# Transformer block with attention, pooled mixing and a gated feed-forward network

A Trainium2 kernel in Tile, and a series of changes to it. Each change is traced through the code, then its result is given.

The kernel keeps fp32 operands as float32r high and low parts, such as the pages made by `split`, and `mm3` adds three products of them into a PSUM bank. Attention runs in four calls of `attend`, each taking eight jobs of two heads by four query blocks; between the steps of a job, `attend` draws steps from a generator `fill` that traces projections or output products. The output projection takes chunks 4 to 7 as seven block products whose operand sums, made on GpSimd in a `quarters` tile, pass through the DRAM tiles `sumd`, while chunks 0 to 3 are plain products. Raw pages, pages and value tiles share slots by tag, such as `"wr"`, `"hi"`, `"vc"` and `"oh"`. Tile derives every semaphore from the tile accesses, so what the author must get right is the order in which the code writes tiles of one tag and the release of each slot.

## The inputs

The reference program's inputs, by name, type and shape:

~~~text
x: float32 [1, 1024, 1024]
norm1_g: float32 [1, 1024]
w_in: float32 [1, 1024, 2056]
b_forget: float32 [1, 8]
w_pool: float32 [1, 4, 128, 128]
pool_scale: float32 [1, 512]
w_out: float32 [1, 1024, 1024]
norm2_g: float32 [1, 1024]
w_gate: float32 [1, 1024, 2816]
w_up: float32 [1, 1024, 2816]
w_down: float32 [1, 2816, 1024]
final_g: float32 [1024]
~~~

## The kernel

This version passes the check below. Parts that the changes do not touch are left out, as marked.

~~~python
from contextlib import ExitStack, contextmanager
import concourse.bass as bass
import concourse.tile as tile
from concourse import mybir
from concourse.masks import make_identity
from concourse._compat import with_exitstack
F32 = mybir.dt.float32
R = mybir.dt.float32r
AF = mybir.ActivationFunctionType
ALU = mybir.AluOpType
PSUM = bass.MemoryType.PSUM
DRAM = bass.MemoryType.DRAM
P = 128
S = 1024
D = 1024
NT = S // P
ND = D // P
H = 8
HD = 64
NPAIR = H // 2
AW = H * HD
F0 = 3 * AW
U0 = F0 + H
WINDOWS = (2, 4, 8, 16)
HALO = 16
D_FF = 2816
NF = D_FF // P
NG = NF // 2
EPS = 1e-6
BIG = 1e38
AUG = 4
VW = 4 * HD
PAIR = (2, 3, 0, 1)
V_FIRST, V_THEN = 2 * AW + VW, 2 * AW
def f32(ap):
    return ap.bitcast(F32)
# ... lines 37 to 53 left out
):
    nc = tc.nc
    xf, of = x[0], out[0]
    def pool(name, side="left", **kw):
        g = tc.tile_pool(name=name, bufs=1, side=side, reuse_waits="tile", **kw)
        return g
    const = ctx.enter_context(pool("const"))
    stat = ctx.enter_context(pool("stat", "right"))
    stat.tile([P, 24], F32, name="edge_right")
    ident = const.tile([P, P], F32, name="ident")
    wmask = const.tile([P, S], F32, name="wmask")
    dram = ctx.enter_context(tc.tile_pool(name="dram", bufs=1, space=DRAM))
# ... lines 66 to 68 left out
    def psum_pool(name):
        if ps_pool[0] is not None:
            ps_pool[0].__exit__(None, None, None)
        if name:
            ps_pool[0] = pool(name, space=PSUM)
            ps_pool[1] = ps_pool[0].__enter__()
    def bank(name, tag, bufs, n=1):
        shape = [P, 512] if n == 1 else [P, n, 512]
        return ps_pool[1].tile(shape, F32, tag=tag, bufs=bufs, name=name)
    neg_half = const.tile([P, 1], F32, name="neg_half")
    half_set = nc.vector.memset(neg_half, -0.5)
    first = const.tile([P, 1], F32, name="first")
# ... lines 81 to 92 left out
    rcount = const.tile([P, HALO], F32, name="rcount")
    for t in range(HALO):
        nc.gpsimd.memset(rcount[:, t : t + 1], 1.0 / (t + 1))
    pscale = const.tile([P, len(WINDOWS)], F32, name="pscale")
    const.tile([P, 56], F32, name="edge_left")
    mixd = dram.tile([ND, P, S], F32, name="mixd")
    augd = dram.tile([H, 2 * AUG, S], F32, name="augd")
    mark = {}
    def split(hi, lo, src, eng=nc.vector):
        mark["hi"] = nc.scalar.activation(out=hi, in_=src, func=AF.Copy)
        return eng.tensor_tensor(out=lo, in0=src, in1=f32(hi), op=ALU.subtract)
    def inv_rms(pl, ss, name):
        ms = pl.tile([P, 1], F32, tag="ms", bufs=4, name=f"ms_{name}")
        nc.gpsimd.tensor_scalar(
            out=ms, in0=ss, scalar1=1.0 / D, scalar2=EPS, op0=ALU.mult, op1=ALU.add
        )
        rstd = pl.tile([P, 1], F32, tag="rstd", bufs=4, name=f"rstd_{name}")
        mark["rstd"] = nc.gpsimd.tensor_tensor(out=rstd, in0=ms, in1=neg_half, op=ALU.pow)
        return rstd
    def rms_rows(pl, src, gb, dst, name, spare=False, junk=None):
        ss = pl.tile([P, 1], F32, tag="ss", bufs=4, name=f"ss_{name}")
# ... lines 114 to 118 left out
        else:
            return nc.vector.scalar_tensor_tensor(
                out=dst, in0=src, scalar=rstd, in1=gb, op0=ALU.mult, op1=ALU.mult
            )
    def turn_half(src, hi, lo, tt, name, tag, a):
        sl = slice(tt * P, (tt + 1) * P)
        z = bank(f"tr{a}_{name}", *tag).rearrange("p (c t) -> p c t", t=P)
        for c in range(4):
            d0 = (4 * a + c) * P
            mark["turned"] = nc.tensor.transpose(z[:, c, :], src[:, d0 : d0 + P], ident)
        cs = slice(4 * a, 4 * a + 4)
        high = nc.scalar.activation(out=hi[:, cs, sl], in_=z, func=AF.Copy)
        low = nc.vector.tensor_tensor(out=lo[:, cs, sl], in0=z, in1=f32(hi[:, cs, sl]), op=ALU.subtract)
        return high, low
    def transpose_split(src, hi, lo, tt, name, tag):
        return [turn_half(src, hi, lo, tt, name, tag, a)[0] for a in range(2)][0]
    def mm3(ps, lh, ll, rh, rl, start, stop, read_open=False):
        kw = dict(skip_group_check=read_open)
        nc.tensor.matmul(ps, lh, rh, start=start, stop=False, **kw)
        nc.tensor.matmul(ps, lh, rl, start=False, stop=False, **kw)
        mark["mm"] = nc.tensor.matmul(ps, ll, rh, start=False, stop=stop, **kw)
    def wsplit(pl, src, name, tags=("wh", "wl"), nb=2, eng=nc.vector):
        wr = wpool.tile([P, 1024], F32, tag="wr", bufs=2, name=f"r_{name}")
        dst = wr if len(src.shape) == 2 else wr.rearrange("p (c e) -> p c e", e=src.shape[2])
        nc.sync.dma_start(out=dst, in_=src)
        if len(tags) == 1:
            both = pl.tile([P, 2, 1024], R, tag=tags[0], bufs=nb, name=f"hl_{name}")
            wh, wl = both[:, 0, :], both[:, 1, :]
        else:
            wh = pl.tile([P, 1024], R, tag=tags[0], bufs=nb, name=f"h_{name}")
            wl = pl.tile([P, 1024], R, tag=tags[1], bufs=nb, name=f"l_{name}")
        split(wh, wl, wr, eng)
        return wh, wl
    def page_tiles(to, name):
        pl, tags, nb = to[0], to[1] if len(to) > 1 else ("wh", "wl"), to[2] if len(to) > 2 else 2
        if len(tags) == 1:
            both = pl.tile([P, 2, 1024], R, tag=tags[0], bufs=nb, name=f"hl_{name}")
            return both[:, 0, :], both[:, 1, :]
        return tuple(pl.tile([P, 1024], R, tag=t, bufs=nb, name=f"{x}_{name}") for x, t in zip("hl", tags))
    def chunk(wt, e):
        return wt.rearrange("p (c e) -> p c e", e=e)
# ... lines 160 to 162 left out
    hTh = hpool.tile([P, ND, S], R, name="hTh")
    hTl = hpool.tile([P, ND, S], R, name="hTl")
    vpool = vpool_g.__enter__()
    vt = {}
    def vtile(p):
        vt[p] = vpool.tile([P, NT, 2, 2 * HD], R, tag=("va", "vb", "vc", "va")[p], bufs=1, name=f"v{p}")
    def vsplit(ps, tt, p0):
        for k in range(2):
            src = ps[:, k * P : (k + 1) * P].rearrange("p (h e) -> p h e", e=HD)
            vh = vt[p0 + k][:, tt, :, 0:HD]
            vl = vt[p0 + k][:, tt, :, HD : 2 * HD]
            nc.scalar.activation(out=vh, in_=src, func=AF.Copy)
            nc.vector.tensor_tensor(out=vl, in0=src, in1=f32(vh), op=ALU.subtract)
    psum_pool("ps_early")
    with pool("early", "right") as ep:
        xts = {}
        def e2(name, dt=F32):
            return ep.tile([P, HALO + S], dt, tag="e2", bufs=9, name=name)
        def xload(tt):
            xts[tt] = ep.tile([P, D], F32, tag="x", bufs=4, name=f"x{tt}") if tt < 4 else e2(f"x{tt}")[:, 0:D]
            nc.sync.dma_start(out=xts[tt], in_=xf[tt * P : (tt + 1) * P, :])
        VF = VW + H
        BLANK, WARM = 5, 5
        SPREAD_ROWS = 4
        HC = ND // 2
        xload(0)
        gb = ep.tile([P, D], F32, name="g1b")
        g8, gcol = e2("g8")[0:ND, 0:P], e2("gcol")[:, 0:ND]
        nc.scalar.dma_start(out=g8, in_=norm1_g[0].rearrange("(c p) -> c p", p=P))
        wvr = ep.tile([P, ND, VF], F32, name="wvr")
        wvh = ep.tile([P, ND, VF], R, name="wvh")
        wvl = ep.tile([P, ND, VF], R, name="wvl")
        HALVES = (slice(0, 512), slice(512, D))
        def wv_load(c0, c1, q=nc.sync):
            q.dma_start(out=wvr[:, c0:c1, :], in_=w_in_r[:, c0:c1, V_FIRST : V_FIRST + VF])
        xload(1)
# ... lines 199 to 203 left out
        bfb = ep.tile([P, 2 * H], F32, name="bfb")[:, 0:H]
# ... lines 205 to 208 left out
        junk = ep.tile([P, D], mybir.dt.bfloat16, name="junk")
# ... lines 210 to 231 left out
        fl = ep.tile([P, NT, H], F32, name="fl")
        copies = []
        FIRST_ROW = (
# ... lines 235 to 238 left out
        def behind(*before):
            with ExitStack() as order:
                for ins in before:
                    order.enter_context(tc.issue_after(ins.ins))
                yield
        def wv_part(q, low):
            cs = slice(2 * q, 2 * q + 2)
            if not low:
                return nc.scalar.activation(out=wvh[:, cs, :], in_=wvr[:, cs, :], func=AF.Copy)
            return nc.gpsimd.tensor_tensor(
                out=wvl[:, cs, :], in0=wvr[:, cs, :], in1=f32(wvh[:, cs, :]), op=ALU.subtract
            )
        def spread_norm(tt, rstd):
            for hs, spread in zip(HALVES, spreads):
                ins = nc.vector.scalar_tensor_tensor(
                    out=xts[tt][:, hs], in0=xts[tt][:, hs], scalar=rstd, in1=spread, op0=ALU.mult, op1=ALU.mult
                )
            return ins
        rstds = {}
        def row_rms(tt, before=()):
            ss = ep.tile([P, 1], F32, tag="ss", bufs=4, name=f"ss_a{tt}")
            square = nc.scalar.activation(out=junk, in_=xts[tt], func=AF.Square, accum_out=ss)
            with behind(*before):
                return square, inv_rms(ep, ss, f"a{tt}")
        def first_rows():
            x0, x1 = xts[0], xts[1]
            sums = [ep.tile([P, 1], F32, tag=t, bufs=4, name=f"{t}_a0") for t in ("ss", "ms")]
# ... lines 266 to 274 left out
            rstd = ep.tile([P, 1], F32, tag="rstd", bufs=4, name="rstd_a0")
# ... lines 276 to 329 left out
        def ft(name):
            return ep.tile([P, NT, H], F32, name=name)
# ... lines 332 to 350 left out
        def decay():
# ... lines 352 to 356 left out
            def row(name, dt=F32):
                return ep.tile([P, S], dt, tag="x", bufs=4, name=name)[0:H, :]
# ... lines 359 to 375 left out
        def mix(g):
            (ph, pl), (wph, wpl) = phl[g], wps[g]
            for tb in range(2):
# ... lines 379 to 383 left out
                else:
                    mo = ap_.tile([P, 512], F32, tag="th", bufs=4, name=f"mo{g}_{tb}")
# ... lines 386 to 388 left out
        def group_project(g, mid=None):
# ... lines 390 to 392 left out
            wpr = ep.tile([P, P], F32, tag="wpr", bufs=2, name=f"wpr{g}")
            nc.sync.dma_start(out=wpr, in_=w_pool[0, g])
            wpp, nb = (ep, 2) if g > 1 else (hpool, 2)
            wps[g] = [wpp.tile([P, P], R, tag=t, bufs=nb, name=f"{t}{g}") for t in ("wph", "wpl")]
# ... lines 397 to 400 left out
            for tb in range(2):
# ... lines 402 to 406 left out
                if mid and tb == 0:
                    mid()
        def group_pool(g, eng):
            u, w = us[g], WINDOWS[g]
            prev, d = u, 1
# ... lines 412 to 434 left out
        def group_split(g, tiles):
            phl[g] = [t[:, 0:S] for t in tiles]
            split(*phl[g], pfs[g][:, 0:S])
        def early_split(g):
            group_split(g, [e2(f"ph{g}", R), e2(f"pl{g}", R)])
        pf01 = vpool.tile([P, 2, S], F32, tag="vc", bufs=1, name="pf01")
# ... lines 441 to 453 left out
    def rotate(tag, n):
        turns[tag] += 1
        return f"{tag}{turns[tag] % n}", 1
# ... lines 457 to 459 left out
    def stack(name, j):
        return ap_.tile([P, S], R, tag=f"st{j}", bufs=6, name=name)
    def project(p, between=None):
        wqk = {}
        for kind in range(2):
            c0 = kind * AW + PAIR[p] * P
            wqk[kind] = [chunk(t, P) for t in wsplit(wpool, w_in_r[:, :, c0 : c0 + P], f"qk{kind}_{p}")]
        for kind in range(2):
            if kind and between:
                between()
            wh, wl = wqk[kind]
            staged = p > 0 and kind == 1
            if staged:
                lows = wpool.tile([P, 2, 512], R, tag="wr", bufs=2, name=f"lo{kind}_{p}")
            one = [stack(f"s1_{kind}_{p}_{j}", j) for j in range(2)]
            two = [stack(f"s2_{kind}_{p}_{j}", j) for j in range(2)]
            stacks[kind, p] = one, two
            for j in range(2):
                nc.sync.dma_start(
                    out=f32(two[j][HD : HD + AUG, :]), in_=augd[2 * PAIR[p] + j, kind * AUG : (kind + 1) * AUG, :]
                )
            sc = -0.125 if kind == 0 else 1.0
            for tb in range(2):
                ts = slice(tb * 512, (tb + 1) * 512)
                ps = bank(f"qk{kind}_{p}_{tb}", "m", 2)
                for c in range(ND):
                    mm3(ps, wh[:, c, :], wl[:, c, :], hTh[:, c, ts], hTl[:, c, ts], c == 0, c == ND - 1)
                    if c < ND - 1:
                        yield
                hi = ap_.tile([P, 512], R, tag="hi", bufs=2, name=f"hi{kind}_{p}_{tb}")
                nc.scalar.activation(out=hi, in_=ps, func=AF.Copy, scale=sc)
                if staged:
                    nc.vector.scalar_tensor_tensor(
                        out=lows[:, tb, :], in0=ps, scalar=sc, in1=f32(hi), op0=ALU.mult, op1=ALU.subtract
                    )
                for j in range(2):
                    js = slice(j * HD, (j + 1) * HD)
                    upper, lower = one[j][HD : 2 * HD, ts], two[j][0:HD, ts]
                    nc.sync.dma_start(out=f32(one[j][0:HD, ts]), in_=f32(hi[js, :]))
                    nc.sync.dma_start(out=f32((lower, upper)[kind]), in_=f32(hi[js, :]))
                    low = (upper, lower)[kind]
                    if staged:
                        nc.sync.dma_start(out=f32(low), in_=f32(lows[js, tb, :]))
                    else:
                        nc.vector.scalar_tensor_tensor(
                            out=low, in0=ps[js, :], scalar=sc, in1=f32(hi[js, :]), op0=ALU.mult, op1=ALU.subtract
                        )
                yield
    def project_v23(side):
        for _ in side:
            pass
        vtile(2)
        vtile(3)
        wv = []
        for a in range(2):
            hl = wsplit(
                wpool, w_in_r[:, a * 4 : (a + 1) * 4, V_THEN : V_THEN + VW], f"v23_{a}"
            )
            wv.append([chunk(t, VW) for t in hl])
        for tt in range(NT):
            ts = slice(tt * P, (tt + 1) * P)
            ps = bank(f"v23_{tt}", "m", 2)
            for c in range(ND):
                wh, wl = wv[c // 4]
                mm3(
                    ps[:, :VW], hTh[:, c, ts], hTl[:, c, ts], wh[:, c % 4, :], wl[:, c % 4, :],
                    c == 0, c == ND - 1,
                )
                if c % 2 == 1 and c < ND - 1:
                    yield
            vsplit(ps, tt, 2)
            yield
    probs = {}
    def scores(h, i):
        p, j = divmod(h, 2)
        q1, q2 = (stacks[0, p][n][j] for n in range(2))
        k1, k2 = (stacks[1, p][n][j] for n in range(2))
        n = (i + 1) * P
        ts = slice(i * P, (i + 1) * P)
        pr = ap_.tile([P, n], F32, tag=f"pr{i}", bufs=1, name=f"p{h}_{i}")
        mn = 3e38
        pieces = -(-n // 512)
        for n0 in range(0, n, n // pieces):
            n1 = n0 + n // pieces
            z = bank(f"z{h}_{i}_{n0}", *rotate("z", 3))[:, : n1 - n0]
            nc.tensor.matmul(z, q1[:, ts], k1[:, n0:n1], start=True, stop=False)
            nc.tensor.matmul(z, q2[0 : HD + AUG, ts], k2[0 : HD + AUG, n0:n1], start=False, stop=True)
            now = ap_.tile([P, 1], F32, tag="mn", bufs=8, name=f"mn{h}_{i}_{n0}")
            nc.vector.tensor_tensor_reduce(
                out=pr[:, n0:n1], in0=z, in1=wmask[:, S - n + n0 : S - n + n1], scale=1.0, scalar=mn,
                op0=ALU.add, op1=ALU.min, accum_out=now,
            )
            mn = now
        rs = ap_.tile([P, 1], F32, tag="rs", bufs=4, name=f"rs{h}_{i}")
        nc.scalar.activation(out=pr[:, :n], in_=pr[:, :n], func=AF.Exp, scale=-1.0, bias=mn, accum_out=rs)
        rr = ap_.tile([P, 1], F32, tag="rr", bufs=4, name=f"rr{h}_{i}")
# ... lines 556 to 560 left out
    def turn(h, sb, pc):
# ... lines 562 to 571 left out
        th = ap_.tile([P, 512], R, tag="th", bufs=4, name=f"th{h}_{sb}_{pc}")
        tl = ap_.tile([P, 512], R, tag="tl", bufs=4, name=f"tl{h}_{sb}_{pc}")
# ... lines 574 to 576 left out
    def values(h, sb, po, piece):
        p, j = divmod(h, 2)
        spans, th, tl = piece
        for s, o, first in spans:
            wd = (2 - first) * P
            for part in (th, tl):
                mark["pv"] = nc.tensor.matmul(
                    po[:, first * P : 2 * P], vt[p][:, s, j, :], part[:, o : o + wd],
                    start=(s == 0 and part is th), stop=(s == 2 * sb + 1 and part is tl),
                )
    def combine(h, sb, po):
        p, j = divmod(h, 2)
        mine = slice(j * HD, (j + 1) * HD)
        other = slice((1 - j) * HD, (2 - j) * HD)
        at = ap_.tile([P, 256], F32, tag="at", bufs=2, name=f"at{h}_{sb}")
        nc.scalar.activation(out=at[mine, :], in_=po[other, 0:256], func=AF.Copy)
        nc.vector.tensor_tensor(out=at[mine, :], in0=po[mine, 0:256], in1=at[mine, :], op=ALU.add)
        nc.sync.dma_start(out=mixd[p, mine, sb * 256 : (sb + 1) * 256], in_=at[mine, :])
    NSB = NT // 2
    jobs = [(h, sb) for h in range(H) for sb in range(NSB)]
    AHEAD = {0: [], 1: [], 2: [], 3: []}
    def job_steps(n):
        h, sb = jobs[n]
        nxt = []
        for m in range(n + 1, len(jobs)):
            if m <= n + LOOK:
                nxt += [(jobs[m][0], 2 * jobs[m][1] + a) for a in range(2)]
        nxt = [t for t in nxt if t not in begun]
        begun.update(nxt)
        po = bank(f"po{h}_{sb}", "po", 1)
        steps = []
        held = []
        def tr(pc):
            held.append(turn(h, sb, pc))
        def pv(pc):
            values(h, sb, po, held[pc])
        t_steps = [[lambda pc=pc: tr(pc)] for pc in range(sb + 1)]
        for pc in range(sb + 1):
            if pc + 1 <= sb:
                t_steps[pc + 1].append(lambda pc=pc: pv(pc))
            else:
                t_steps.append([lambda pc=pc: pv(pc), lambda: combine(h, sb, po)])
        z_steps = [[lambda t=t: scores(*t)] for t in nxt]
        while t_steps or z_steps:
            if t_steps:
                steps.append(t_steps.pop(0))
            k = -(-len(z_steps) // max(1, len(t_steps)))
            for _ in range(k if t_steps else len(z_steps)):
                steps.append(z_steps.pop(0))
        return steps
    LOOK = 1
    begun = set()
    def attend(p, fill, counts, drain=True, side=iter(())):
        if p == 0:
            for t in [(0, 0), (0, 1)]:
                begun.add(t)
                scores(*t)
        done = 0
        total = sum(counts)
        for n in range(2 * NSB):
            steps = job_steps(2 * NSB * p + n)
            quota = counts[n]
            given = 0
            for k, step in enumerate(steps):
                for f in step:
                    f()
                next(side, None)
                want = quota * (k + 1) // len(steps)
                while given < want and next(fill, StopIteration) is not StopIteration:
                    given += 1
        if drain:
            for _ in fill:
                pass
    for n, _ in enumerate(project(0)):
        if n in (1, 9):
            g = 1 if n == 1 else 0
            group_split(g, [stack(f"ph{g}", 0), stack(f"pl{g}", 1)])
        if n in (7, 15):
            mix(1 if n == 7 else 0)
    def both(*gens):
        for g in gens:
            yield from g
    def page_source(kind, c):
        row = (PAIR[c] if c < NPAIR else c) * P
        return mixd[c] if kind == "mix" else w_out[0, row : row + P, :]
    sumd = {(kind, i): dram.tile([P, 4, 512], F32, name=f"sumd_{kind}{i}") for kind in ("mix", "wo") for i in range(2)}
    rounds = [("wo", 0), ("wo", 1), ("mix", 0), ("mix", 1)]
    quarters = {}
    def quarter_load(r):
        kind, i = rounds[r]
        t = quarters[r] = vpool.tile([P, 4, 512], F32, tag="vc", bufs=1, name=f"quarters{r}")
        for k in range(2):
            dst = t[:, 2 * k : 2 * k + 2, :].rearrange("p a e -> p (a e)")
            nc.sync.dma_start(out=dst, in_=page_source(kind, NPAIR + 2 * k + i))
    def quarter_sums(r):
        q0, q1, q2, q3 = (quarters[r][:, n, :] for n in range(4))
        sub, add = ALU.subtract, ALU.add
        if rounds[r][0] == "mix":
            todo = ((q3, q1, q3, add), (q1, q0, q1, sub), (q0, q3, q0, sub), (q2, q2, q0, sub))
        else:
            todo = ((q0, q1, q0, sub), (q1, q3, q1, sub), (q3, q3, q0, sub), (q2, q2, q3, sub))
        for out, in0, in1, op in todo:
            nc.gpsimd.tensor_tensor(out=out, in0=in0, in1=in1, op=op)
            yield
            yield
    def quarter_store(r):
        nc.sync.dma_start(out=sumd[rounds[r]], in_=quarters[r])
    def side_steps():
        for r in range(len(rounds)):
            quarter_load(r)
            for _ in range(3):
                yield
            yield from quarter_sums(r)
            for _ in range(2):
                yield
            quarter_store(r)
            yield
    side = side_steps()
    attend(0, project(1), [5, 4, 4, 3, 8, 6, 6, 0], side=side)
    attend(1, both(project(2), project_v23(side)), [10, 7, 6, 8, 10, 8, 12, 0], side=side)
    W, VB, VC = (wpool,), (vpool, ("vb",), 1), (vpool, ("vc",), 1)
    ST0, ST1 = (ap_, ("st0", "st0"), 6), (ap_, ("st1", "st1"), 6)
    raw_pages, operands = {}, {}
    QUARTER = dict(
        mix=dict(P1=(0, 0), P2=(1, 0), P4=(1, 1), P6=0, P7=1, P3=2, P5=3),
        wo=dict(P1=(0, 0), P2=(1, 0), P3=(1, 1), P5=0, P7=1, P4=2, P6=3),
    )
    LATE = (("wo", 2), ("mix", 2), ("wo", 3))
    def raw_page(kind, c):
        if (kind, c) in LATE:
            ts = [ap_.tile([P, 512], F32, tag="hi", bufs=2, name=f"r_{kind}{c}_{i}") for i in range(2)]
        else:
            whole = wpool.tile([P, 1024], F32, tag="wr", bufs=2, name=f"r_{kind}{c}")
            ts = [whole[:, i * 512 : (i + 1) * 512] for i in range(2)]
        raw_pages[kind, c] = ts if (kind, c) in LATE else [whole]
        if not isinstance(c, str) and (kind, c) not in LATE:
            nc.sync.dma_start(out=whole, in_=page_source(kind, c))
            return
        for i, t in enumerate(ts):
            if not isinstance(c, str):
                src = page_source(kind, c)[:, i * 512 : (i + 1) * 512]
            elif isinstance(QUARTER[kind][c], int):
                src = sumd[kind, i][:, QUARTER[kind][c], :]
            else:
                at = QUARTER[kind][c]
                src = page_source(kind, NPAIR + 2 * at[0] + i)[:, at[1] * 512 : (at[1] + 1) * 512]
            nc.sync.dma_start(out=t, in_=src)
    def split_page(kind, c, to, eng):
        hi, lo = operands[kind, c] = page_tiles(to, f"{kind}{c}")
        raws = raw_pages.pop((kind, c))
        n = 1024 // len(raws)
        for i, raw in enumerate(raws):
            split(hi[:, i * n : (i + 1) * n], lo[:, i * n : (i + 1) * n], raw, eng)
    def first_chunk():
        for kind, to in (("mix", VB), ("wo", W)):
            raw_page(kind, 0)
            split_page(kind, 0, to, nc.gpsimd)
        raw_page("mix", "P2")
    attend(2, project(3, first_chunk), [5, 2, 1, 6, 14, 7, 7, 1])
    hpool_g.__exit__(None, None, None)
    ORDER = (0, 4, 1, 5, 2, 3, 6, 7)
    xw = ctx.enter_context(pool("xw"))
    XW = (("r1", 2), ("r0", 2), ("s1", 1), ("s2", 1), ("s3", 1), ("s4", 1))
    def xw_tile(tag, name, shape=None):
        return xw.tile(list(shape or (P, dict(XW)[tag], 1024)), F32, tag=tag, bufs=1, name=name)
    def xw_rows(order, name):
        rows, left = {}, list(order)
        for tag, n in XW:
            t = xw_tile(tag, f"{name}_{tag}")
            for k in range(n):
                rows[left.pop(0)] = t[:, k, :]
        return rows
    x2 = xw_rows([tt for a in range(NT // 2) for tt in (a, a + NT // 2)], "x2")
    junk2 = xw.tile([P, D], mybir.dt.bfloat16, name="junk2")
    x2d = [dram.tile([P, D], F32, name=f"x2d{tt}") for tt in range(NT)]
    def x2_load(tt):
        nc.sync.dma_start(out=x2[tt], in_=xf[tt * P : (tt + 1) * P, :])
    op_g = pool("outp")
    op = op_g.__enter__()
    row_banks = [("m", 2)]
    row_count = [0]
    def rows2(lhs, rhs, tt, name):
        ts = slice(tt * P, (tt + 1) * P)
        for hf in range(2):
            hs = slice(hf * 512, (hf + 1) * 512)
            ps = bank(f"{name}_{tt}_{hf}", *row_banks[row_count[0] % len(row_banks)])
            row_count[0] += 1
            for n, ((lh, ll), (rh, rl)) in enumerate(zip(lhs, rhs)):
                mm3(ps, lh[:, ts], ll[:, ts], rh[:, hs], rl[:, hs], n == 0, n == len(lhs) - 1)
            nc.vector.tensor_tensor(out=x2[tt][:, hs], in0=ps, in1=x2[tt][:, hs], op=ALU.add)
            yield
    M, O = (op, ("mh", "ml")), (op, ("oh", "ol"))
    def x2_half(tt, hf):
        return x2[tt][:, hf * 512 : (hf + 1) * 512]
    def half_load(tt, hf):
        nc.sync.dma_start(out=x2_half(tt, hf), in_=xf[tt * P : (tt + 1) * P, hf * 512 : (hf + 1) * 512])
    def add_to(tt, hf, ps):
        out = x2_half(tt, hf)
        nc.vector.tensor_tensor(out=out, in0=ps, in1=out, op=ALU.add)
    def part(ps, k, c, start, stop):
        (ah, al), (bh, bl) = operands["mix", k], operands["wo", k]
        for i in range(2):
            ts, hs = slice(i * 512 + c * P, i * 512 + (c + 1) * P), slice(i * 512, (i + 1) * 512)
            mm3(ps, ah[:, ts], al[:, ts], bh[:, hs], bl[:, hs], start and i == 0, stop and i == 1, True)
    def whole(ps, tt, hf, start, stop):
        (ah, al), (bh, bl) = operands["mix", 0], operands["wo", 0]
        ts, hs = slice(tt * P, (tt + 1) * P), slice(hf * 512, (hf + 1) * 512)
        mm3(ps, ah[:, ts], al[:, ts], bh[:, hs], bl[:, hs], start, stop, True)
    NH = NT // 2
    V, G = nc.vector, nc.gpsimd
    SPLITS = [
        ("mix", "P2", M, G, -1), ("wo", "P2", O, V, 0), ("mix", "P7", M, G, 2), ("wo", "P7", O, V, 3),
        ("mix", "P4", ST1, G, 5), ("wo", "P4", VC, V, 6), ("mix", "P1", M, G, 8), ("wo", "P1", O, V, 9),
        ("mix", "P6", M, G, 12), ("wo", "P6", O, G, 13), ("mix", "P5", ST0, G, 14), ("wo", "P5", W, V, 15),
        ("mix", "P3", ST1, G, 16), ("wo", "P3", VC, G, 18), ("wo", 1, O, V, 24), ("mix", 1, M, G, 24),
        ("wo", 2, O, V, 26), ("mix", 2, M, G, 27), ("wo", 3, W, V, 30),
    ]
    FIRST_LATE = len(SPLITS) - len(LATE)
    HALF_LOADS = {
        0: [(0, 0), (1, 0)], 1: [(2, 0), (3, 0)], 5: [(4, 0), (5, 0)], 7: [(6, 0), (7, 0)],
        12: [(0, 1), (1, 1)], 16: [(2, 1), (3, 1)],
    }
    def ahead_of(s):
        for n, (kind, c, to, eng, at) in enumerate(SPLITS):
            if at == s:
                split_page(kind, c, to, eng)
                after = n + 1 if (kind, c) in LATE else n + 2
                if after < len(SPLITS) and (SPLITS[after][:2] not in LATE or (kind, c) in LATE or after == FIRST_LATE):
                    raw_page(*SPLITS[after][:2])
        for tt, hf in HALF_LOADS.get(s, []):
            half_load(tt, hf)
    def output_steps():
        held = {}
        def fresh(k, c):
            held[c] = bank(f"{k}_{c}", "m", 2)
            return held[c]
        def alone(c):
            for tt in (NH + 2 * c, NH + 2 * c + 1):
                ps = fresh("o0", tt)
                whole(ps, tt, 1, True, True)
                add_to(tt, 1, ps)
        def link(k, down, right, start, stop, more=False):
            def do(c):
                ps = fresh(f"o{k}", c) if start else held[c]
                part(ps, k, c, start, stop and not more)
                tt = c + down * NH
                if more:
                    whole(ps, tt, right, False, stop)
                add_to(tt, right, ps)
            return do
        def chain(*links):
            return [(link(*args), 2 * n + c) for n in range(2) for args in links for c in range(2)]
        order = [(alone, 0), (alone, 1)]
        order += chain(("P2", 0, 0, True, True, True))
        order += chain(("P7", 1, 1, True, False), ("P4", 1, 0, False, True, True))
        order += chain(
            ("P1", 0, 0, True, False), ("P6", 1, 0, False, False), ("P5", 1, 1, False, False),
            ("P3", 0, 1, False, True, True),
        )
        for s, (f, c) in enumerate(order):
            ahead_of(s)
            f(c)
            yield
        ahead_of(len(order))
    raw_page(*SPLITS[1][:2])
    for tt in range(NH, NT):
        half_load(tt, 1)
    ahead_of(-1)
    fill = output_steps()
    attend(3, fill, [2, 3, 4, 3, 4, 4, 3, 2], drain=False)
    last = {
        k: [operands[kind, 1]] for k, kind in (("lhs", "mix"), ("rhs", "wo"))
    }
    def page(tag, name):
        return [wpool.tile([P, 1024], R, tag=t, bufs=2, name=f"{name}_{x}") for t, x in zip(tag, "hl")]
    def mix_halves(c):
        raw = vpool.tile([P, 2, 1024], F32, tag="va", bufs=1, name=f"r_mix{c}")[:, 0, :]
        hi, lo = page(("wr", "wr"), f"mix{c}")
        halves = [slice(a * 512, (a + 1) * 512) for a in range(2)]
        for hs in halves:
            nc.sync.dma_start(out=raw[:, hs], in_=mixd[c][:, hs])
        for hs in halves:
            split(hi[:, hs], lo[:, hs], raw[:, hs])
        return hi, lo
    last["lhs"].append(mix_halves(3))
    gb2 = wmask
    nc.sync.dma_start(out=gb2, in_=norm2_g[0].partition_broadcast(P))
    def last_row(tt):
        for hf, _ in enumerate(rows2(last["lhs"], last["rhs"], tt, "o2")):
            hs = slice(hf * 512, (hf + 1) * 512)
            mark["store", tt, hf] = nc.sync.dma_start(out=x2d[tt][:, hs], in_=x2[tt][:, hs])
    normed = {}
    def norm2(tt):
        return rms_rows(stat, x2[tt], gb2, x2[tt], f"b{tt}", junk=junk2)
    def norm2_aside(tt):
        ss = stat.tile([P, 1], F32, tag="ss", bufs=4, name=f"ss_b{tt}")
        nc.scalar.activation(out=junk2, in_=x2[tt], func=AF.Square, accum_out=ss)
        rstd = inv_rms(stat, ss, f"b{tt}")
        normed[tt] = [wk_tile("h", 10, f"nx{tt}_{a}") for a in range(2)]
        for a, t in enumerate(normed[tt]):
            hs = slice(a * 512, (a + 1) * 512)
            ins = nc.vector.scalar_tensor_tensor(
                out=t, in0=x2[tt][:, hs], scalar=rstd, in1=gb2[:, hs], op0=ALU.mult, op1=ALU.mult
            )
        return ins
    next(fill)
    with tc.issue_after(mark["pv"].ins):
        for _ in fill:
            pass
    last["rhs"] += [operands["wo", 2], operands["wo", 3]]
    last["lhs"].insert(1, operands["mix", 2])
    last_row(ORDER[0])
    norm2(ORDER[0])
    late_g.__exit__(None, None, None)
    blk_g = pool("blk", "right")
    blk = blk_g.__enter__()
    KEYS = ("b11", "b21", "t2", "t3", "t1", "b22", "t4")
    IN_V = dict(b22h="va", t4h="vb", t4l="vc")
    def blk_tile(key, shape, dt, name):
        pl, tag = (vpool, IN_V[key]) if key in IN_V else (blk, key)
        return pl.tile(shape, dt, tag=tag, bufs=1, name=name)
    wgu = [w[0].rearrange("(c p) f -> p c f", p=P) for w in (w_gate, w_up)]
    BANKS = dict(zip([(c, n) for c in ("c1", "c2", "c3") for n in range(2)], ("z0", "z1", "z2", "tp0", "tp1", "po")))
    tbank = {}
    TURNS = dict(zip(ORDER, ("c3", "c2", "c1", "c3", "c1", "c2", "c3")))
    def turn2(tt):
        for a in range(2):
            at = (BANKS[TURNS[tt], a], 1) if tt != ORDER[-1] else ("m", 2)
            z = tbank[tt, a] = bank(f"tr{a}_b{tt}", *at)
            row = normed[tt][a] if tt in normed else x2[tt][:, a * 512 : (a + 1) * 512]
            for c in range(4):
                cs = slice(c * P, (c + 1) * P)
                mark["turn", tt] = nc.tensor.transpose(z[:, cs], row[:, cs], ident)
    def place(key, a, src, eng):
        ts = slice(a * P, (a + 1) * P)
        hi, lo = (t[:, :, ts] for t in blocks[key])
        return split(hi, lo, src.rearrange("p (c t) -> p c t", t=P), eng)
    def upper_blocks(a):
        place("b11", a, tbank[a, 0], nc.vector)
        place("b21", a, tbank[a, 1], nc.vector)
        for n in range(2):
            nc.scalar.activation(out=x2[a][:, n * 512 : (n + 1) * 512], in_=tbank[a, n], func=AF.Copy)
    def lower_steps(b):
# ... lines 920 to 922 left out
        t2, t3 = x2[b][:, 0:512], x2[b][:, 512:D]
        eng = nc.vector if b in ORDER[-2:] else nc.gpsimd
        def sub(out, in0, in1):
            return lambda: nc.vector.tensor_tensor(out=out, in0=in0, in1=in1, op=ALU.subtract)
        def copied():
            nc.scalar.activation(out=t3, in_=b12, func=AF.Copy)
            return sub(t3, b22, t3)()
        def block(key, src, eng):
            return lambda: place(key, a, src, eng)
        return dict(
            t1=sub(t1, b12, t1), t2=sub(t2, b22, t1), t3=copied, t4=sub(t4, t4, t2),
            T1=block("t1", t1, eng), T2=block("t2", t2, eng), T3=block("t3", t3, eng), T4=block("t4", t4, eng),
            B=block("b22", b22, nc.vector),
        )
    def lower_blocks(b):
        steps = lower_steps(b)
        for k in ("t1", "t2", "T2", "T1", "t3", "B", "T3", "t4", "T4"):
            steps[k]()
    def turned_blocks(tt):
        (upper_blocks if tt < NT // 2 else lower_blocks)(tt)
    FIRST = ("P1", "P2", "P6", "P5", "P7", "P3", "P4")
    PRODUCTS = ("P1", "P2", "P6", "P7", "P5", "P3", "P4")
    BLOCK = dict(P1="b11", P2="b21", P6="t2", P7="t3", P5="t1", P3="b22", P4="t4")
    BANK = dict(P1="c1", P6="c1", P5="c1", P3="c1", P2="c2", P7="c3", P4="c3")
    FRESH = ("P1", "P2", "P7")
    CLOSING = ("P2", "P3", "P4")
# ... lines 949 to 951 left out
    def gu_page(name, src, raw=None):
# ... lines 953 to 956 left out
        if raw:
            r = vpool.tile([P, 2, 1024], F32, tag=raw, bufs=1, name=f"r_{name}")[:, :, 0:512]
# ... lines 959 to 983 left out
    def gu_raw(j, f, halves=(0, 1)):
        if 0 in halves:
            raws[j, f] = xw_tile(f"r{f if j else 1 - f}", f"r{f}_{j}")
        f0 = (2 * j + f) * P
        cs = slice(halves[0] * 4, halves[-1] * 4 + 4)
        for n in range(2):
            dst = raws[j, f][:, n, :].rearrange("p (c e) -> p c e", e=P)
            nc.sync.dma_start(out=dst[:, cs, :], in_=wgu[n][:, cs, f0 : f0 + P])
# ... lines 992 to 1010 left out
    hsd = {(k, j): dram.tile([P, 512], F32, name=f"hsd{k}_{j}") for k in PRODUCTS for j in range(NG)}
    def wk_tile(tag, bufs, name):
        return wk.tile([P, 512], F32, tag=tag, bufs=bufs, name=name)
    def gu_parts(j):
        r0, r1 = raws[j, 0], raws[j, 1]
        return r0[:, :, 0:512], r0[:, :, 512:1024], r1[:, :, 0:512], r1[:, :, 512:1024]
    def gu_sums(j):
        a11, a12, a21, a22 = gu_parts(j)
        s1, s2, s3, s4 = (xw_tile(f"s{i}", f"s{i}_{j}", (P, 2, 512)) for i in (1, 2, 3, 4))
        g = nc.gpsimd.tensor_tensor
        g(out=s1, in0=a21, in1=a22, op=ALU.add)
        g(out=s2, in0=s1, in1=a11, op=ALU.subtract)
        g(out=s3, in0=a11, in1=a21, op=ALU.subtract)
        g(out=s4, in0=a12, in1=s2, op=ALU.subtract)
        return dict(P1=a11, P2=a12, P6=s2, P7=s3, P5=s1, P3=s4, P4=a22)
# ... lines 1026 to 1028 left out
    def first_page(k):
        pages[0, k] = gu_page(f"gu0_{k}", operands[0][k])
        return mark["page"]
    def sum1(n):
        return nc.vector.tensor_tensor(out=s1[n], in0=a21[:, n, :], in1=a22[:, n, :], op=ALU.add)
    def sum2(n):
        return nc.vector.tensor_tensor(out=s2[n], in0=s1[n], in1=a11[:, n, :], op=ALU.subtract)
    def sum3():
        s3 = operands[0]["P7"] = [wk_tile("h", 10, f"s3_0{n}") for n in range(2)]
        for n in range(2):
            ins = nc.vector.tensor_tensor(out=s3[n], in0=a11[:, n, :], in1=a21[:, n, :], op=ALU.subtract)
        return ins
    def sum4(n):
        s4 = operands[0].setdefault("P3", [])
        s4.append(wk_tile("h", 10, f"s4_0{n}"))
        return nc.vector.tensor_tensor(out=s4[n], in0=a12[:, n, :], in1=s2[n], op=ALU.subtract)
    def step(tt, k):
        return lambda: lower_steps(tt)[k]()
    def behind(do):
        def run():
            with tc.issue_after(mark["hi"].ins):
                return do()
        return run
# ... lines 1052 to 1069 left out
    def snap(j, key, n):
        tag = ("h", 10) if (j, key) == (0, "sU4") else ("su" if key == "sU2" else "sp", 2)
        t = snaps[j, key, n] = wk_tile(*tag, f"sn{j}_{key}{n}")
        nc.scalar.activation(out=t, in_=banks["c1", n], func=AF.Copy)
    spills = []
    feats = {}
    def feature(j, name, key):
        t = feats[name] = wk_tile("h", 10, f"{name}_{j}")
        if key:
            spills.append((hsd[key, j], t))
        return t
    def corner(j, name, key, src, to):
        h = feature(j, name, to)
        q = wk_tile("q", 2, f"q{name}_{j}")
# ... lines 1084 to 1091 left out
    def feature_sum(j, name, key, a, b, op):
        t = feature(j, name, key)
        eng = nc.gpsimd if j + 1 < NG else nc.vector
        eng.tensor_tensor(out=t, in0=feats[a], in1=feats[b], op=op)
    def spill(q=nc.scalar):
        while spills:
            d, h = spills.pop(0)
            q.dma_start(out=d, in_=h)
    def h22_from(j):
        return "P5" if j else "P7"
    def after(j, k):
        if k in ("P1", "P6", "P5"):
            for n in range(2):
# ... lines 1105 to 1143 left out
    GROUPS = ((0, 1), (2, 3, 4), (5, 6, 7), (8, 9, 10))
# ... lines 1145 to 1147 left out
    PAGES = (("t3h", "t3l", "t1h", "t1l"), ("b22h", "b22l", "t4h", "t4l"))
    SUMS = dict(P5="b21h", P6="b21l", P7="t2h", P4="t2l")
# ... lines 1150 to 1152 left out
    def down_raw(b, par):
# ... lines 1154 to 1156 left out
        else:
            t = late["p"].tile([P, len(g), D], F32, tag=f"wd{par}", bufs=1, name=f"r_wd{par}_{b}")
# ... lines 1159 to 1163 left out
    def down_sum(b, k):
        a0, a1 = dict(P5=("b12", "P1"), P6=("P3", "P5"), P7=("P3", "b12"), P4=("P2", "P6"))[k]
        t = blk_tile(SUMS[k], [P, len(GROUPS[b]), 512], F32, f"sum{k}_{b}")
        eng = nc.gpsimd if b == 0 or (b, k) == (1, "P5") else nc.vector
        eng.tensor_tensor(out=t, in0=moving[b, a0], in1=moving[b, a1], op=ALU.subtract)
        moving[b, k] = t
    def down_load(i):
        b, k = steps2[i]
        n = len(GROUPS[b])
        if b == 0:
            r = wpool.tile([P, n, 512], F32, tag="wr", bufs=2, name=f"r_f{i}")
# ... lines 1175 to 1179 left out
    def down_page(i):
        b, k = steps2[i]
        n = len(GROUPS[b])
        fh, fl, wh, wl = (blk_tile(t, [P, n, 512], R, f"d{i}_{m}") for m, t in enumerate(PAGES[i % 2]))
        split(wh, wl, moving[b, k])
        split(fh, fl, raw2.pop(i))
        stationary[i] = fh, fl, wh, wl
# ... lines 1187 to 1203 left out
    def sides(tt):
        return halves if tt < NT // 2 else halves[::-1]
    LAST_ROW = NT // 2 - 1
    def final_early(tt):
        e = sides(tt)[0]
        part = early[tt] = late["p"].tile([P, 16], F32, name=f"sse{tt}")[:, 0:1]
        nc.scalar.activation(out=junk2[:, e], in_=x2[tt][:, e], func=AF.Square, accum_out=part)
        if tt == LAST_ROW:
            nc.gpsimd.tensor_scalar(out=part, in0=part, scalar1=1.0 / D, scalar2=EPS, op0=ALU.mult, op1=ALU.add)
        else:
            nc.gpsimd.tensor_scalar(out=part, in0=part, scalar1=D * EPS, scalar2=None, op0=ALU.add)
        nc.gpsimd.tensor_tensor(out=x2[tt][:, e], in0=x2[tt][:, e], in1=gfb[:, e], op=ALU.mult)
    def final_rms(tt):
        l = sides(tt)[1]
        ss = stat.tile([P, 1], F32, tag="ss", bufs=4, name=f"ss_c{tt}")
        mark["sq"] = nc.scalar.activation(out=junk2[:, l], in_=x2[tt][:, l], func=AF.Square, accum_out=ss)
        ms = stat.tile([P, 1], F32, tag="ms", bufs=4, name=f"ms_c{tt}")
# ... lines 1221 to 1223 left out
        rstds[tt] = stat.tile([P, 1], F32, tag="rstd", bufs=4, name=f"rstd_c{tt}")
# ... lines 1225 to 1236 left out
    def last_block(ps, g, ts, operands):
# ... lines 1238 to 1241 left out
        sums = [stat.tile([P, 1], F32, tag=t, bufs=4, name=f"{t}_c{tt}") for t in ("ss", "ms")]
# ... lines 1243 to 1259 left out
    ADDS = dict(P1=(0, 0), P2=(0, 0), P6=(1, 0), P7=(1, 1), P5=(1, 1), P4=(1, 0), P3=(0, 1))
    finished = []
    held = {}
    for i, (b, k) in enumerate(steps2):
# ... lines 1264 to 1279 left out
        for c in range(NT // 2):
# ... lines 1281 to 1285 left out
            if last_group and k == "P3" and c == LAST_ROW:
# ... lines 1287 to 1290 left out
                rstds[c] = stat.tile([P, 1], F32, tag="rstd", bufs=4, name=f"rstd_c{c}")
# ... lines 1292 to 1315 left out
_INS = [
# ... lines 1317 to 1319 left out
_OUTS = [((1, S, D), "float32")]
def kernel(**inputs):
# ... lines 1322 to 1328 left out
    for name in _INS:
        a = _np.ascontiguousarray(inputs[name])
        arrays[f"in_{name}_dram"] = a
        args.append(
            nc.dram_tensor(f"in_{name}_dram", a.shape, _mybir.dt.from_np(a.dtype), kind="ExternalInput").ap()
        )
    for i, (shape, dtype) in enumerate(_OUTS):
        dt = _mybir.dt.from_np(_np.dtype(dtype))
        args.append(nc.dram_tensor(f"out_{i}_dram", shape, dt, kind="ExternalOutput").ap())
# ... lines 1338 to 1342 left out
~~~

## The check

Each version is built for the chip and then run in the instruction-level simulator with its race detector on. The run must end, and the outputs must be finite and agree with the reference within bounds. A version can fail by a data race (a PSUM bank conflict among them), a semaphore race, a deadlock, NaN or inf, wrong values, a read of memory that it has not written, or a refusal by the build. The simulator fills memory that was never written with NaN and refuses most reads of bytes that still belong to an earlier tile. Tile gives a tile its slot at its first write; tiles of one tag take their slots in the order in which the code first writes them, while other ready work may be reordered; a deadlock over slots is found when the kernel is built.

## Change 1, to the kernel above

~~~diff
--- before.py
+++ after.py
@@ -505,9 +505,7 @@
                             out=low, in0=ps[js, :], scalar=sc, in1=f32(hi[js, :]), op0=ALU.mult, op1=ALU.subtract
                         )
                 yield
-    def project_v23(side):
-        for _ in side:
-            pass
+    def project_v23():
         vtile(2)
         vtile(3)
         wv = []
@@ -626,7 +624,7 @@
         return steps
     LOOK = 1
     begun = set()
-    def attend(p, fill, counts, drain=True, side=iter(())):
+    def attend(p, fill, counts, drain=True, events={}):
         if p == 0:
             for t in [(0, 0), (0, 1)]:
                 begun.add(t)
@@ -634,13 +632,14 @@
         done = 0
         total = sum(counts)
         for n in range(2 * NSB):
+            for do in events.get(n, []):
+                do()
             steps = job_steps(2 * NSB * p + n)
             quota = counts[n]
             given = 0
             for k, step in enumerate(steps):
                 for f in step:
                     f()
-                next(side, None)
                 want = quota * (k + 1) // len(steps)
                 while given < want and next(fill, StopIteration) is not StopIteration:
                     given += 1
@@ -670,30 +669,27 @@
             nc.sync.dma_start(out=dst, in_=page_source(kind, NPAIR + 2 * k + i))
     def quarter_sums(r):
         q0, q1, q2, q3 = (quarters[r][:, n, :] for n in range(4))
-        sub, add = ALU.subtract, ALU.add
+        def go(out, in0, in1, op=ALU.subtract):
+            nc.gpsimd.tensor_tensor(out=out, in0=in0, in1=in1, op=op)
         if rounds[r][0] == "mix":
-            todo = ((q3, q1, q3, add), (q1, q0, q1, sub), (q0, q3, q0, sub), (q2, q2, q0, sub))
+            go(q3, q1, q3, ALU.add)
+            go(q1, q0, q1)
+            go(q0, q3, q0)
+            go(q2, q2, q0)
         else:
-            todo = ((q0, q1, q0, sub), (q1, q3, q1, sub), (q3, q3, q0, sub), (q2, q2, q3, sub))
-        for out, in0, in1, op in todo:
-            nc.gpsimd.tensor_tensor(out=out, in0=in0, in1=in1, op=op)
-            yield
-            yield
+            go(q0, q1, q0)
+            go(q1, q3, q1)
+            go(q3, q3, q0)
+            go(q2, q2, q3)
     def quarter_store(r):
         nc.sync.dma_start(out=sumd[rounds[r]], in_=quarters[r])
-    def side_steps():
-        for r in range(len(rounds)):
-            quarter_load(r)
-            for _ in range(3):
-                yield
-            yield from quarter_sums(r)
-            for _ in range(2):
-                yield
-            quarter_store(r)
-            yield
-    side = side_steps()
-    attend(0, project(1), [5, 4, 4, 3, 8, 6, 6, 0], side=side)
-    attend(1, both(project(2), project_v23(side)), [10, 7, 6, 8, 10, 8, 12, 0], side=side)
+    def side(job):
+        r, k = divmod(job, 3)
+        return [lambda: (quarter_load, quarter_sums, quarter_store)[k](r)]
+    attend(0, project(1), [5, 4, 4, 3, 8, 6, 6, 0], events={n: side(n) for n in range(8)})
+    attend(
+        1, both(project(2), project_v23()), [10, 7, 6, 8, 10, 8, 12, 0], events={n: side(8 + n) for n in range(4)}
+    )
     W, VB, VC = (wpool,), (vpool, ("vb",), 1), (vpool, ("vc",), 1)
     ST0, ST1 = (ap_, ("st0", "st0"), 6), (ap_, ("st1", "st1"), 6)
     raw_pages, operands = {}, {}
~~~

The change replaces the `side_steps` generator, advanced inside `attend` and drained by `project_v23`, with `events` that run `quarter_load`, `quarter_sums` and `quarter_store` at job starts. Two things are to be checked: whether all four rounds are stored to `sumd` before `vt[2]` takes the `"vc"` slot, and whether each `go` call in `quarter_sums` reads its inputs before a later one overwrites them.

`attend(0, ...)` receives `side(n)` for n = 0 to 7, and `attend(1, ...)` receives `side(8 + n)` for n = 0 to 3. `divmod(job, 3)` makes these load, sums and store of rounds 0 to 3 in order, and each call of `side` binds its own `r` and `k`. Job 11, `quarter_store(3)`, runs at the start of n = 3 in `attend(1, ...)`. The fill has then given 10 + 7 + 6 = 23 steps, and 31 when that job ends. `project(2)` yields 2 x 2 x 8 = 32 times, so `vtile(2)` is reached by draw 33, in n = 4, and `vsplit` writes it later still. All four stores precede it on the single `"vc"` slot.

For `"mix"`, q3 takes q1 + q3, q1 takes q0 - q1, q0 takes the new q3 - q0, and q2 loses the new q0. For `"wo"`, q0 takes q1 - q0, q1 takes q3 - q1, q3 loses the new q0, and q2 loses the new q3. Every original is read before its overwrite, and Tile orders these accesses, so `QUARTER` finds the sums it names.

Verdict: it passes the check.

Result: the version passed the check.

## Change 2, on top of change 1

~~~diff
--- before.py
+++ after.py
@@ -697,32 +697,21 @@
         mix=dict(P1=(0, 0), P2=(1, 0), P4=(1, 1), P6=0, P7=1, P3=2, P5=3),
         wo=dict(P1=(0, 0), P2=(1, 0), P3=(1, 1), P5=0, P7=1, P4=2, P6=3),
     )
-    LATE = (("wo", 2), ("mix", 2), ("wo", 3))
     def raw_page(kind, c):
-        if (kind, c) in LATE:
-            ts = [ap_.tile([P, 512], F32, tag="hi", bufs=2, name=f"r_{kind}{c}_{i}") for i in range(2)]
-        else:
-            whole = wpool.tile([P, 1024], F32, tag="wr", bufs=2, name=f"r_{kind}{c}")
-            ts = [whole[:, i * 512 : (i + 1) * 512] for i in range(2)]
-        raw_pages[kind, c] = ts if (kind, c) in LATE else [whole]
-        if not isinstance(c, str) and (kind, c) not in LATE:
-            nc.sync.dma_start(out=whole, in_=page_source(kind, c))
+        t = raw_pages[kind, c] = wpool.tile([P, 1024], F32, tag="wr", bufs=2, name=f"r_{kind}{c}")
+        if not isinstance(c, str):
+            nc.sync.dma_start(out=t, in_=page_source(kind, c))
             return
-        for i, t in enumerate(ts):
-            if not isinstance(c, str):
-                src = page_source(kind, c)[:, i * 512 : (i + 1) * 512]
-            elif isinstance(QUARTER[kind][c], int):
-                src = sumd[kind, i][:, QUARTER[kind][c], :]
+        at = QUARTER[kind][c]
+        for i in range(2):
+            if isinstance(at, int):
+                src = sumd[kind, i][:, at, :]
             else:
-                at = QUARTER[kind][c]
                 src = page_source(kind, NPAIR + 2 * at[0] + i)[:, at[1] * 512 : (at[1] + 1) * 512]
-            nc.sync.dma_start(out=t, in_=src)
+            nc.sync.dma_start(out=t[:, i * 512 : (i + 1) * 512], in_=src)
     def split_page(kind, c, to, eng):
-        hi, lo = operands[kind, c] = page_tiles(to, f"{kind}{c}")
-        raws = raw_pages.pop((kind, c))
-        n = 1024 // len(raws)
-        for i, raw in enumerate(raws):
-            split(hi[:, i * n : (i + 1) * n], lo[:, i * n : (i + 1) * n], raw, eng)
+        pages = operands[kind, c] = page_tiles(to, f"{kind}{c}")
+        split(*pages, raw_pages.pop((kind, c)), eng)
     def first_chunk():
         for kind, to in (("mix", VB), ("wo", W)):
             raw_page(kind, 0)
@@ -787,7 +776,6 @@
         ("mix", "P3", ST1, G, 16), ("wo", "P3", VC, G, 18), ("wo", 1, O, V, 24), ("mix", 1, M, G, 24),
         ("wo", 2, O, V, 26), ("mix", 2, M, G, 27), ("wo", 3, W, V, 30),
     ]
-    FIRST_LATE = len(SPLITS) - len(LATE)
     HALF_LOADS = {
         0: [(0, 0), (1, 0)], 1: [(2, 0), (3, 0)], 5: [(4, 0), (5, 0)], 7: [(6, 0), (7, 0)],
         12: [(0, 1), (1, 1)], 16: [(2, 1), (3, 1)],
@@ -796,9 +784,8 @@
         for n, (kind, c, to, eng, at) in enumerate(SPLITS):
             if at == s:
                 split_page(kind, c, to, eng)
-                after = n + 1 if (kind, c) in LATE else n + 2
-                if after < len(SPLITS) and (SPLITS[after][:2] not in LATE or (kind, c) in LATE or after == FIRST_LATE):
-                    raw_page(*SPLITS[after][:2])
+                if n + 2 < len(SPLITS):
+                    raw_page(*SPLITS[n + 2][:2])
         for tt, hf in HALF_LOADS.get(s, []):
             half_load(tt, hf)
     def output_steps():
@@ -841,7 +828,7 @@
     fill = output_steps()
     attend(3, fill, [2, 3, 4, 3, 4, 4, 3, 2], drain=False)
     last = {
-        k: [operands[kind, 1]] for k, kind in (("lhs", "mix"), ("rhs", "wo"))
+        k: [operands[kind, c] for c in (1, 2) if (kind, c) in operands] for k, kind in (("lhs", "mix"), ("rhs", "wo"))
     }
     def page(tag, name):
         return [wpool.tile([P, 1024], R, tag=t, bufs=2, name=f"{name}_{x}") for t, x in zip(tag, "hl")]
@@ -879,8 +866,7 @@
     with tc.issue_after(mark["pv"].ins):
         for _ in fill:
             pass
-    last["rhs"] += [operands["wo", 2], operands["wo", 3]]
-    last["lhs"].insert(1, operands["mix", 2])
+    last["rhs"].insert(2, operands["wo", 3])
     last_row(ORDER[0])
     norm2(ORDER[0])
     late_g.__exit__(None, None, None)
~~~

The change drops `LATE`, loads every raw page into a `"wr"` tile two entries ahead, and builds `last` from the pages present in `operands`. Two things are to be checked: whether `last["lhs"]` and `last["rhs"]` pair chunks 1, 2 and 3 in `rows2`, and whether the raw tile of `("wo", 3)` can get a `"wr"` slot alongside the `mix_halves(3)` tiles.

The counts of `attend(3, ...)` sum to 25, so steps 0 to 24 of `output_steps` are traced when `last` is built. `SPLITS` places `("wo", 2)` at 26 and `("mix", 2)` at 27, so of chunks 1 and 2 `operands` holds chunk 1 alone. `last["lhs"]` becomes chunks 1 and 3, and `insert(2, ...)` on a list of one makes `last["rhs"]` chunks 1 and 3. The pairs match, but chunk 2 is missing, so the sum is wrong. That would appear only when values are compared, after the build.

The tag `"wr"` has two slots. Its tiles come in the order `r_wo2`, `r_mix2` (both at step 24), `mix3_h`, `mix3_l`, then `r_wo3`, requested at step 26. The splits at 26 and 27 free both slots, and the two `mix3` pages fill both. `r_wo3` now waits for a `mix3` page. Those pages stay until their readers finish, and one reader is `last_row(ORDER[0])`. Its second `mm3` multiplies `mix3` by `operands["wo", 3]`, which `split_page` makes from `r_wo3`. Its load waits for that same slot, so the circle is closed at build time.

Verdict: it deadlocks.

Result: the version deadlocked.

~~~text
DeadlockException: Deadlock detected!
Tile r1_0_4782 (needed by I-4783, InstDMACopy from kernel.py::973) is waiting for a slot of tag 'r0' of pool 'xw' (bufs=1); all of that tag's slots are held by x2_r0_3529.
Tile r_wo3_4401 (needed by I-4402, InstDMACopy from kernel.py::703) is waiting for a slot of tag 'wr' of pool 'wpool' (bufs=2); all of that tag's slots are held by mix3_h_4381, mix3_l_4382.
Tile o2_4_0_4495 (needed by I-4496, InstMatmult from kernel.py::137) is waiting for a slot of tag 'm' of pool 'ps_attn' (bufs=2); all of that tag's slots are held by o2_0_0_4445, o2_0_1_4454.
If the tiles on a line above must be live at the same time, raise bufs= for their tag or give some of them another tag.
  line 1320, in kernel: with _tile.TileContext(nc, schedule_with_timeline_sim=True) as tc:
~~~

## Change 3, on top of change 1

~~~diff
--- before.py
+++ after.py
@@ -796,9 +796,8 @@
         for n, (kind, c, to, eng, at) in enumerate(SPLITS):
             if at == s:
                 split_page(kind, c, to, eng)
-                after = n + 1 if (kind, c) in LATE else n + 2
-                if after < len(SPLITS) and (SPLITS[after][:2] not in LATE or (kind, c) in LATE or after == FIRST_LATE):
-                    raw_page(*SPLITS[after][:2])
+                if n + 2 < len(SPLITS):
+                    raw_page(*SPLITS[n + 2][:2])
         for tt, hf in HALF_LOADS.get(s, []):
             half_load(tt, hf)
     def output_steps():
~~~

The change makes `ahead_of` call `raw_page` two entries ahead for every entry of `SPLITS`, the `LATE` pages included. Two things are to be checked: whether each `LATE` page's `"hi"` tiles can get their two slots once the preceding page's `split_page` has read them, and whether every `split_page` finds its own entry in `raw_pages`, loaded exactly once.

The `"hi"` tag has `bufs=2`, and each `LATE` page takes two tiles. Entries 14 and 15, both at step 24, now load entries 16 `("wo", 2)` and 17 `("mix", 2)`; entry 16, at step 26, loads entry 18 `("wo", 3)`. The `"mix"` pair waits until the split of `("wo", 2)` has read its tiles. That split needs `r_wo2` and a slot of `"oh"` and `"ol"`, left by `("wo", "P6")`, which steps 24 and 25 read last. Nothing there needs the `"mix"` pair. The split of `("mix", 2)` likewise takes the `"mh"` and `"ml"` slots of `("mix", "P6")` and then frees `"hi"` for `("wo", 3)`. The waits form a line, not a circle.

Entry 0 is loaded in `first_chunk` and entry 1 before `ahead_of(-1)`. Entries 0 to 16 then load entries 2 to 18, one each. The steps in `SPLITS` never fall, and at step 24 the loop visits 14 before 15, so each load precedes its split. The three late entries load at 24, 24 and 26 and are popped at 26, 27 and 30.

Verdict: it passes the check.

Result: the version passed the check.

## Change 4, to the kernel above

~~~diff
--- before.py
+++ after.py
@@ -640,7 +640,6 @@
             for k, step in enumerate(steps):
                 for f in step:
                     f()
-                next(side, None)
                 want = quota * (k + 1) // len(steps)
                 while given < want and next(fill, StopIteration) is not StopIteration:
                     given += 1
~~~

The change removes the `next(side, None)` call from the step loop of `attend`, leaving the loop at the top of `project_v23` to advance `side`. Two things are to be checked: whether all four `quarters` tiles pass through the `"vc"` slot before `vt[2]` is first written, and whether every `sumd` tile is stored before `raw_page` reads it.

`project_v23` begins with `for _ in side:` and only then calls `vtile(2)`. `side_steps` has yielded nothing before that point, so this loop runs all four rounds from the start; the yields inside it are only pauses. It is reached in `attend(1, ...)`: `project(2)` yields 2 x 2 x 8 = 32 times, the first four counts give 10 + 7 + 6 + 8 = 31, and draw 33 in job n = 4 enters `project_v23`. Each round writes one `quarters` tile on the single `"vc"` slot, sums it on GpSimd, and releases it after `quarter_store`. `vt[2]` is first written by `vsplit`, after the loop, so the slot passes through rounds 0, 1, 2, 3 and then to `vt[2]`. None of these rounds reads `vt[2]`.

The first `raw_page` with an integer `QUARTER` value is `("mix", "P7")`, called from `ahead_of(-1)` after `attend(2, ...)`. The `raw_page("mix", "P2")` inside `first_chunk` has a tuple and reads `page_source`. All four stores were traced in `attend(1, ...)`, and Tile makes each later load wait for the store to that DRAM tile.

Verdict: it passes the check.

Result: the version passed the check.
